# A change to a kernel

A Trainium2 kernel in raw Bass. Each change is traced through the code before it is run; then its result is given, and at the end why.

## The inputs

From the reference program:

~~~python
D_MODEL = 1024
BATCH = 1
SEQ = 256
DEPTH = 1
D_MIX = D_MODEL
D_LRU = D_MIX // 2
D_ATTN = D_MIX - D_LRU
N_LRU_BLOCKS = 8
LRU_BLOCK = D_LRU // N_LRU_BLOCKS
CONV_WIDTH = 4
LRU_C = 8.0
N_HEADS = 8
HEAD_DIM = D_ATTN // N_HEADS
MOBA_BLOCK = 256
MOBA_TOPK = 3
Q_CHUNK = 32
REL_BUCKETS = 32
REL_MAX_DIST = 128
N_GROUPS = 4
EXPERTS_PER_GROUP = 8
N_EXPERTS = N_GROUPS * EXPERTS_PER_GROUP
EXPERT_TOPK = 2
D_EXPERT = 256
MOE_ROWS = 128
LN_EPS = 1e-5
DEEPNORM_ALPHA = (2.0 * DEPTH) ** 0.25
DEEPNORM_BETA = (8.0 * DEPTH) ** -0.25
N_MOD = 6
D_IN_PROJ = 2 * D_LRU + 3 * D_ATTN
DEPTH_2 = 4
N_MIXERS = 3
N_SUB = 3
NORM_EPS = 1e-6
D_FF = 2816
MACARON_W = 0.5
N_A = (DEPTH_2 + 2) // 3
N_B = (DEPTH_2 + 1) // 3
N_C = DEPTH_2 // 3
N_A_VRES = max(N_A - 1, 0)
RW_HEAD = 64
RW_HEADS = D_MODEL // RW_HEAD
RW_DECAY_LORA = max(32, int(round(1.8 * D_MODEL ** 0.5 / 32)) * 32)
RW_AAA_LORA = max(32, int(round(1.8 * D_MODEL ** 0.5 / 32)) * 32)
RW_GN_EPS = 64e-5
MB_GROUPS = 8
def setup_inputs(seed=0):
    out = dict(first_inputs(seed))
    for name, value in second_inputs(seed + 1).items():
        if name != "x":
            out[name + "_2"] = value
    return out
def setup_inputs(seed=0):
    import zlib
    import numpy as np
    out = dict(_drawn_inputs(seed))
    spreads = {}
    factors = {'b_ada': 3.141,
     'conv_b': 7.651,
     'w_gate_a': 2.778,
     'b_gate_a': 8.0,
     'b_gate_x': 8.0,
     'norm_lru_g': 8.0,
     'norm_attn_g': 8.0,
     'b_router_group': 8.0,
     'b_router_expert': 26.595,
     'rw_w1_2': 8.0,
     'rw_w2_2': 8.0,
     'rw_a0_2': 6.151,
     'rw_k_k_2': 3.685,
     'rw_k_a_2': 3.339,
     'rw_ln_w_2': 5.434,
     'rw_ln_b_2': 8.0,
     'rw_v0_2': 64.0,
     'rw_v1_2': 21.52,
     'mb_conv_b_2': 7.457,
     'mb_D_2': 3.614,
     'mb_norm_g_2': 4.056,
     'sw_q_norm_2': 8.0,
     'sw_k_norm_2': 8.0,
     'sw_sinks_2': 64.0,
     'rw_v2_2': 8.0}
    for name, (base, spread) in spreads.items():
        noise = np.random.default_rng([zlib.crc32(name.encode()), seed]).standard_normal(out[name].shape)
        drawn = base * np.exp(spread * noise) if base else spread * noise
        out[name] = jnp.asarray(drawn.astype(out[name].dtype))
    for name, factor in factors.items():
        out[name] = (out[name] * factor).astype(out[name].dtype)
    return out
~~~

## The kernel

This version passes the check below. Parts that the changes do not touch are left out, as marked.

~~~python
from contextlib import ExitStack
import numpy as np
import concourse.bass as bass
from concourse import mybir
P = 128
SEQ = 256
D = 1024
KC = D // P
D_LRU, D_ATTN = 512, 512
HEADS_A, HEAD = 8, 64
REL_BUCKETS, REL_MAX_DIST = 32, 128
N_GROUPS, PER_GROUP = 4, 8
# ... lines 13 to 25 left out
SLOTS, UNIT = 4, 6144
LEVELS = 6
HALF = P // 2
# ... lines 29 to 111 left out
    rows, at = [], 0
# ... lines 113 to 179 left out
    place, at = {}, 0
# ... lines 181 to 188 left out
        at, n = place[name]
# ... lines 190 to 214 left out
    at, n = place["router_b"]
# ... lines 216 to 222 left out
    place, at = {}, 0
# ... lines 224 to 231 left out
        at, n = place[name]
# ... lines 233 to 237 left out
    row, col = i[:, None] % HALF, np.arange(HALF)[None, :]
# ... lines 239 to 268 left out
        self.sem = nc.semaphore(name).__enter__()
        self.before = 0
        self.made = 0
    def count(self, n):
        self.made += n
        return n
    def at(self, k):
        return self.before + k
# ... lines 277 to 280 left out
        self.rows, _ = stream_rows(place, fill)
# ... lines 282 to 284 left out
        at = nc.sbuf_base
        self.ring = sb("ring", [P, SLOTS, UNIT])
        self.ring_split = [nc.alloc_sbuf_tensor_at(f"ring_split{q}", [P, UNIT], mybir.dt.float32r, offset=at + 4 * UNIT * q)
                           for q in range(SLOTS)]
        at = nc.sbuf_base
        self.bufs = sb("bufs", [P, 10, 2048])
# ... lines 291 to 295 left out
        at = nc.sbuf_base
        self.w_spare = nc.alloc_sbuf_tensor("w_spare", [P, D], mybir.dt.float32r)
        self.spare = nc.alloc_sbuf_tensor_at("spare", [P, D], F32, offset=at)
        self.consts = sb("consts_sb", [P, const_plan()[0]["band"][0]])
        self.cols = sb("cols_sb", [P, column_plan()[1]])
        self.mod = sb("mod", [P, 9 * KC])
        self.mod_sums = sb("mod_sums", [P, 9 * KC])
# ... lines 303 to 311 left out
        self.psum = nc.alloc_psum_tensor("banks", [P, 8, 512], F32)
# ... lines 313 to 319 left out
    def split_buf(self, i, n=1):
        return self.bufs_split[:, i:i + n, :].rearrange("p b (c t) -> p (b c) t", t=SEQ)
    def weight_slots(self, i):
        return [self.bufs_split[:, i, 0:D], self.bufs_split[:, i, D:2 * D], self.w_spare[:]]
    def const(self, name):
        at, n = const_plan()[0][name]
        return self.consts[:, at:at + n]
    def load_const(self, sync, name, dst):
        at, n = const_plan()[0][name]
# ... lines 329 to 331 left out
    def col(self, name):
        at, n = column_plan()[0][name]
        return self.cols[:, at:at + n]
    def event(self, name):
        if name not in self.names:
            self.names[name] = Event(self.nc, name)
        return self.names[name]
# ... lines 339 to 360 left out
        unit, at, n, _ = self.place[key]
# ... lines 362 to 372 left out
    def project(self, pe, key, rhs, out, done=None, kcs=KC, m=P, arrived=None):
        w = self.weights(pe, key).rearrange("p (k m) -> p k m", k=kcs)
        for k in range(kcs):
            if arrived:
                pe.wait_ge(arrived.sem, arrived.at(k + 1))
            last = pe.matmul(out, w[:, k, :], rhs(k), start=(k == 0), stop=(k == kcs - 1))
        self.used(pe, key, last, done)
def weight_high(core, act, b, key, slots, done):
    if b < core.split_early:
        return
    high = core.event("w_high")
    unit, at, n, _ = core.place[key]
    act.wait_ge(core.loaded[unit % SLOTS].sem, 16 * (unit // SLOTS + 1))
    if b >= len(slots):
        act.wait_ge(done.sem, done.at(b - len(slots) + 1))
    act.activation(slots[b % len(slots)], core.ring[:, unit % SLOTS, at:at + n], ACT.Copy).then_inc(high.sem, high.count(1))
def weight_low(core, dve, b, key, slots):
    if b < core.split_early:
        return
    high, low = core.event("w_high"), core.event("w_low")
    unit, at, n, _ = core.place[key]
    dve.wait_ge(high.sem, high.at(b + 1 - core.split_early))
    dve.tensor_tensor(core.ring_split[unit % SLOTS][:, at:at + n], core.ring[:, unit % SLOTS, at:at + n],
                      slots[b % len(slots)].bitcast(F32), ALU.subtract).then_inc(low.sem, low.count(1))
def weight_parts(core, b, key, slots, kcs=KC):
    unit, at, n, _ = core.place[key]
# ... lines 399 to 404 left out
def project_split(core, pe, b, key, slots, x, out, done, kcs=KC):
    low = core.event("w_low")
    w = weight_parts(core, b, key, slots, kcs)
    if b >= core.split_early:
        pe.wait_ge(low.sem, low.at(b + 1 - core.split_early))
    for k in range(kcs):
        last = three_products(pe, out, [part[:, k, :] for part in w], [part[:, k, :] for part in x], k == 0, k == kcs - 1)
    core.used(pe, key, last, done)
def project_first_pair(core, pe, keys, slots, x, bank, arrived, done, kcs=KC, per=1):
    low = core.event("w_low")
# ... lines 415 to 440 left out
        def _(sync):
            s = core.event("stored")
            sync.dma_start(out.rearrange("(c p) t -> p c t", p=P), core.x[:]).then_inc(s.sem, s.count(16))
            sync.wait_ge(s.sem, s.at(16))
    core.end_stage()
def ada_quarter(core, dve, q, slot, c_row, into):
    done = core.event("ada_step")
    w = slot[:, q * D:(q + 1) * D]
    dve.tensor_tensor_reduce(w, w, c_row, 1.0, 0.0, ALU.mult, ALU.add, into).then_inc(done.sem, 1)
FIRST_HALVES, SECOND_HALVES = 4, 4
def first_ada_stage(core, x_in, cent, squares):
    slots = [core.bufs[:, 4 + 2 * q:6 + 2 * q, :].rearrange("p b n -> p (b n)") for q in range(3)] + [core.ring[:, 2, 0:4 * D]]
    c_row = core.bufs[:, 3, D:2 * D]
# ... lines 454 to 457 left out
    with core.nc.Block() as block:
# ... lines 459 to 461 left out
        c_loaded, silu_ready, step = core.event("c_loaded"), core.event("c_silu"), core.event("ada_step")
# ... lines 463 to 483 left out
        def _(act):
            act.wait_ge(c_loaded.sem, c_loaded.at(16))
            act.activation(c_row, c_row, ACT.Silu).then_inc(silu_ready.sem, silu_ready.count(1))
            act.wait_ge(consts_loaded.sem, consts_loaded.at(16))
            act.activation(core.zeros[:].rearrange("p (a t) -> p a t", t=P), core.const("zeros").unsqueeze(1).to_broadcast([P, 4, P]), ACT.Copy)
            center_on_scalar(core, act, cent, squares, centered, squared)
            root_of_tokens(core, act)
            for h in range(HEADS_A):
                act.wait_ge(distances.sem, distances.at(h + 1))
                act.activation(rows[h // 4][:, (h % 4) * 512:(h % 4 + 1) * 512], bank(h), ACT.Copy)\
                    .then_inc(copied.sem, copied.count(1))
        @block.gpsimd
        def _(pool):
            pair_sums(core, pool, squares, squared, core.event("x_paired"), per=2)
# ... lines 498 to 519 left out
        def _(dve):
            def quarters(k):
# ... lines 522 to 539 left out
            link(dve.tensor_tensor(core.mod[:, 0:n], core.mod_sums[:, 0:n], core.col("b_ada")[:, 0:n], ALU.add))
# ... lines 541 to 544 left out
def pair_sums(core, pool, squares, squared, paired, per=1, offset=0, pairs=KC // 2):
# ... lines 546 to 549 left out
def token_sums(core, pe, rows, bank, arrived, summed, n=KC, per=1, first=0):
# ... lines 551 to 567 left out
def spread_tokens(core, pe, column, bank, spread, at=0):
# ... lines 569 to 575 left out
        at = t * heads + 2 * c
# ... lines 577 to 585 left out
def root_of_tokens(core, act, turn=0, n=2):
# ... lines 587 to 589 left out
def inverse_root_of_tokens(core, dve, bank, count, eps, turn=0, n=2):
# ... lines 591 to 600 left out
    def __init__(self, core, kind, squares, bank, eps=NORM_EPS, turn=0):
        self.core, self.kind, self.squares, self.bank, self.eps, self.turn = core, kind, squares, bank, eps, turn
# ... lines 603 to 608 left out
        core = self.core
# ... lines 610 to 649 left out
def center_stage(core, cent, squares, gain, shift, dst, pre=None, then=None):
# ... lines 651 to 653 left out
        after = NextNorm(core, then, squares, 6, turn=1) if then else None
        center_paired = core.event("center_paired")
        @block.tensor
        def _(pe):
            inverse = core.event("inverse")
            token_sums(core, pe, squares[:, 0:KC:2, :], 4, center_paired, summed, n=KC // 2)
            pe.wait_ge(inverse.sem, inverse.at(1))
            spread_tokens(core, pe, 2, ROOT_BANK, spread)
            if after:
                after.on_tensor(pe)
        @block.scalar
        def _(act):
            center_on_scalar(core, act, cent, squares, centered, squared)
            root_of_tokens(core, act)
            for c in range(KC):
                apply_shift(core, act, dst, cent, shift, c, shifted)
                if c and then == "root":
                    after.square(act, c - 1)
            if then == "root":
                after.square(act, KC - 1)
                root_of_tokens(core, act, turn=1)
        @block.gpsimd
        def _(pool):
            pair_sums(core, pool, squares, squared, center_paired, per=2)
            if after:
                after.on_gpsimd(pool)
# ... lines 680 to 698 left out
        def _(pe):
            inverse = core.event("inverse")
            token_sums(core, pe, squares, 4, squared, summed, n=n)
            token_sums(core, pe, squares, 6, squared, summed, n=n, first=n)
            pe.wait_ge(inverse.sem, inverse.at(1))
            for q in range(2):
                spread_tokens(core, pe, 2 + 2 * q, ROOT_BANK, spread, at=q * SEQ)
        @block.scalar
        def _(act):
            for c in range(KC):
                act.activation(squares[:, c, :], rows[:, c, :], ACT.Square).then_inc(squared.sem, squared.count(1))
            root_of_tokens(core, act, n=4)
        @block.vector
        def _(dve):
            dve.wait_ge(summed.sem, summed.at(2))
            inverse_root_of_tokens(core, dve, 4, float(n * P), LN_EPS, n=4)
            dve.wait_ge(spread.sem, spread.at(2))
            for c in range(KC):
                dve.scalar_tensor_tensor(rows[:, c, :], rows[:, c, :], gains[c // n][:, c % n:c % n + 1],
                                         core.psum[:, ROOT_BANK, (c // n) * SEQ:(c // n + 1) * SEQ], ALU.mult, ALU.mult)
    core.end_stage()
def glu_stage(core, key, n, src, residual, ada=None, shift=None, early=0, pre=None, then=None, next_key=None, ahead=None):
# ... lines 721 to 727 left out
    after = NextNorm(core, then, core.buf(6), 0) if then else None
    next_early = 2 if next_key else 0
    with nc.Block() as block:
        y_done = core.event("glu_down_done")
        u_high, u_low, high, low, piece_used, act_done, h_ready, h_high, h_low = (core.event(s) for s in (
            "u_high", "u_low", "w_high", "w_low", "piece_used", "glu_silu", "glu_hidden", "h_high", "h_low"))
        kept = core.event("ada_kept")
        step, ada_loaded = core.event("ada_step"), [core.event(f"ada_loaded{q}") for q in range(4)]
        c_loaded, c_ready = core.event("c_loaded"), core.event("c_silu")
        layer, range0, ranges = ada or (0, 0, 0)
        half0 = 2 * (6 + 9 * layer + range0)
        ada_slot = core.bufs[:, 6:8, :].rearrange("p b n -> p (b n)")
        c_row = core.bufs[:, 9, 0:D]
# ... lines 741 to 765 left out
        def _(sync):
            if ranges:
                sync.dma_start(c_row, core.c_rows[1:2, :].to_broadcast([P, D])).then_inc(c_loaded.sem, c_loaded.count(16))
            core.load_ahead(sync, (key, n - 1))
        @block.tensor
        def _(pe):
# ... lines 772 to 775 left out
            def up_products(j, at, ada_half=None):
                if j >= 2:
                    pe.wait_ge(h_ready.sem, h_ready.at(at - 1))
                for b in range(4):
                    number, slot = up_piece(at, b), (b + 1) % 3
# ... lines 781 to 802 left out
            def down_products(j, at, last_unit=False):
                pe.wait_ge(h_low.sem, h_low.at(at))
                for f in range(2):
                    slot = (f + 1) % 3 if last_unit else (f + 2) % 3
# ... lines 807 to 907 left out
            def _(pool):
                after.on_gpsimd(pool)
        @block.vector
        def _(dve):
# ... lines 912 to 925 left out
            def sum_quarter(column, k, q):
                dve.wait_ge(ada_loaded[q].sem, ada_loaded[q].at(k * 16 + 16))
                ada_quarter(core, dve, q, ada_slot, c_row, column)
# ... lines 929 to 938 left out
            def unit(j, at, ada_half):
                def ada(q):
# ... lines 941 to 990 left out
            def ahead_low(b):
                key, slot = ahead[0][b], ahead[1][b]
                unit, at, size, _ = core.place[key]
                dve.wait_ge(high.sem, high.at(6 * n + b + 1))
                nc.vector.tensor_tensor(core.ring_split[unit % SLOTS][:, at:at + size], core.ring[:, unit % SLOTS, at:at + size],
                                        slot.bitcast(F32), ALU.subtract).then_inc(low.sem, 1)
            link = chain(core, dve, "dve")
            if pre:
                dve.wait_ge(step.sem, step.at(8 * ranges))
# ... lines 1000 to 1025 left out
    core.split_early = len(ahead[0]) if ahead else 0
# ... lines 1027 to 1036 left out
def first_projection_stage(core, rows, shift, raw, xc, y_act, qk, v_tok):
    raw_rows = raw[:, 0:4 * (SEQ + 3)].rearrange("p (c t) -> p c t", c=4)
    u = (core.split_buf(0), core.split_buf(9))
    slots, v_slots = core.weight_slots(8), [core.bufs_split[:, 4, :], core.bufs_split[:, 5 + 1, :]]
    keys = [("w_in", j) for j in range(16)]
    with core.nc.Block() as block:
        projected, raw_copied, u_high, u_low, convolved, summed = (
# ... lines 1044 to 1051 stand in the diff
        def v_piece(p, low=False):
            unit, at, n, _ = core.place[("w_v", p)]
# ... lines 1054 to 1064 stand in the diff
            sync.wait_ge(u_low.sem, u_low.at(KC))
            core.load_ahead(sync, ("gate_x", 0))
        @block.tensor
        def _(pe):
            project_first_pair(core, pe, keys[0:2], slots, u, core.psum[:, 0, :], u_low, projected)
            for b in range(2, 16):
                project_split(core, pe, b, keys[b], slots, u, pair(b // 2)[:, b % 2, :], projected)
            pe.wait_ge(raw_copied.sem, raw_copied.at(2))
            for p in range(2):
                pe.wait_ge(v_low.sem, v_low.at(p + 1))
                w = [part.rearrange("p (k m) -> p k m", k=KC) for part in (v_slots[p], v_piece(p, low=True))]
# ... lines 1076 to 1082 left out
        def _(act):
            def evacuate(g):
                act.wait_ge(projected.sem, projected.at(2 * g + 2))
                if g == 2:
                    act.wait_ge(rows_stored.sem, rows_stored.made)
                if g < 4:
# ... lines 1089 to 1095 stand in the diff
            for b in range(3, 16):
# ... lines 1097 to 1111 stand in the diff
            w = core.col("conv_w")
            n = 4 * FIRST_HALVES
            def convolve(g):
# ... lines 1115 to 1117 left out
                for k in range(4):
                    for c in (2 * g, 2 * g + 1):
                        tap, column = raw_rows[:, c, k:k + SEQ], w[:, 4 * k + c:4 * k + c + 1]
                        if k == 0:
                            last = dve.tensor_scalar(xc[:, c, :], tap, column, core.col("conv_b")[:, c:c + 1], ALU.mult, ALU.add)
                        else:
                            last = dve.scalar_tensor_tensor(xc[:, c, :], tap, column, xc[:, c, :], ALU.mult, ALU.add)
# ... lines 1125 to 1135 stand in the diff
                if c in (2, 4, 6):
                    weight_low(core, dve, c // 2 - 1, keys[c // 2 - 1], slots)
                if c:
                    split_low(core, dve, u[1], rows, u[0], shift, c - 1, u_high, u_low)
            split_low(core, dve, u[1], rows, u[0], shift, KC - 1, u_high, u_low)
            for b in range(3, 16):
# ... lines 1142 to 1160 stand in the diff
    neg, pos, e, t, z, sp, c8, nc8 = (s[:, 4 * k:4 * k + 4] for k in range(8))
    with core.nc.Block() as block:
# ... lines 1163 to 1167 left out
        def _(sync):
            for t in range(2):
                for h in range(HEADS_A):
                    src = bass.AP(core.scratch.tensor, h * 2 * SEQ + (SEQ - 1) - t * P, [[HEADS_A * 2 * SEQ - 1, P], [1, SEQ]])
                    sync.dma_start(bias[:, h, t, :], src).then_inc(read.sem, read.count(16))
            sync.wait_ge(read.sem, read.at(16 * 16))
        @block.tensor
        def _(pe):
            for g, key in enumerate(("gate_a", "gate_x")):
                w = core.weights(pe, (key, 0)).rearrange("p (c m) -> p c m", c=4)
                for c in range(4):
                    last = pe.matmul(bank(g)[:, c, :], w[:, c, :], xc[:, c, :], start=True, stop=True)
                core.used(pe, (key, 0), last, gate_sums)
# ... lines 1181 to 1217 left out
def attention_stage(core, heads, q, k, v, bias, out, s_buf, p_buf, pt_buf, sinks=None):
# ... lines 1219 to 1222 left out
    with core.nc.Block() as block:
# ... lines 1224 to 1285 left out
        def _(act):
            def exps(h):
# ... lines 1288 to 1290 left out
                for t in range(2):
                    if sinks is not None:
                        act.activation(stat(h, 3)[:, t:t + 1], sinks[:, h:h + 1], ACT.Exp, bias=stat(h, 1)[:, t:t + 1])
                    e = act.activation(p_buf(h)[:, t, :], s_buf(h)[:, t, :], ACT.Exp, bias=stat(h, 1)[:, t:t + 1],
                                       accum_out=stat(h, 2)[:, t:t + 1])
                e.then_inc(exped.sem, exped.count(1))
            def turned_copy(h):
# ... lines 1298 to 1300 left out
                act.activation(pt_buf(h), bank(1, h), ACT.Copy).then_inc(turned_sb.sem, turned_sb.count(1))
            def head_out(h):
                act.wait_ge(attended.sem, attended.at(h + 1))
                base = HEAD * (h % 2)
                act.activation(out(h), bank(2, h)[base:base + HEAD, 0, :], ACT.Copy).then_inc(stored.sem, stored.count(1))
# ... lines 1306 to 1315 left out
def first_output_stage(core, merged, residual, pre, c_row):
# ... lines 1317 to 1325 stand in the diff
            for k in range(count):
                if k >= 2:
                    sync.wait_ge(step.sem, step.at(4 * (k - 1)))
                sync.dma_start(slots[k % 2], core.ada[first + k, :, :]).then_inc(ada_loaded[k % 2].sem, ada_loaded[k % 2].count(16))
# ... lines 1330 to 1350 stand in the diff
                residual(dve, y, c).then_inc(after.ready.sem, after.ready.count(1))
            after.on_vector(dve)
    core.end_stage()
def output_stage(core, key, n, rows, high, low, slots, residual, pre, next_key=None):
    y = core.psum[:, 0:4, :].rearrange("p b (c t) -> p (b c) t", t=SEQ)
    after = NextNorm(core, "root", core.buf(9), 4)
# ... lines 1357 to 1359 left out
    keys = [(key, j) for j in range(KC)]
    with core.nc.Block() as block:
        projected, w_high, w_low, u_high, u_low = (core.event(s) for s in ("projected", "w_high", "w_low", "u_high", "u_low"))
# ... lines 1363 to 1365 left out
        def _(sync):
            core.load_ahead(sync, keys[-1])
        @block.tensor
        def _(pe):
            project_first_pair(core, pe, keys[0:2], slots, (high, low), core.psum[:, 0, :], u_low, projected, kcs=n, per=2)
            for b in range(2, KC):
                project_split(core, pe, b, keys[b], slots, (high, low), y[:, b, :], projected, kcs=n)
            after.on_tensor(pe)
        @block.scalar
        def _(act):
            for c in range(0, n, 2):
                act.activation(high[:, c:c + 2, :], rows[:, c:c + 2, :], ACT.Copy).then_inc(u_high.sem, u_high.count(1))
# ... lines 1378 to 1383 left out
            for b in range(next_early):
                act.activation(w_split[:, b, 0, :], piece(b), ACT.Copy).then_inc(w_high.sem, 1)
            after.on_scalar(act)
        @block.gpsimd
        def _(pool):
            after.on_gpsimd(pool)
        @block.vector
        def _(dve):
            link = chain(core, dve, "dve")
            pre(dve, link)
            for c in range(0, n, 2):
                dve.wait_ge(u_high.sem, u_high.at(c // 2 + 1))
                dve.tensor_tensor(low[:, c:c + 2, :], rows[:, c:c + 2, :], high[:, c:c + 2, :].bitcast(F32), ALU.subtract)\
                    .then_inc(u_low.sem, u_low.count(1))
# ... lines 1398 to 1401 left out
            for b in range(next_early):
                dve.wait_ge(w_high.sem, w_high.at(KC + b + 1))
                dve.tensor_tensor(w_split[:, b, 1, :], piece(b), w_split[:, b, 0, :].bitcast(F32), ALU.subtract).then_inc(w_low.sem, 1)
# ... lines 1405 to 1410 left out
def moe_stage(core, u, residual, gate):
# ... lines 1412 to 1418 left out
    at = 2 * n
# ... lines 1420 to 1432 left out
    over, group = tile(1, G), tile(1, 1)
# ... lines 1434 to 1440 left out
    ada_slot = core.bufs[:, 6:8, :].rearrange("p b n -> p (b n)")
    silu_a = [core.bufs[:, 8, q * SEQ:(q + 1) * SEQ] for q in range(2)]
    hidden = [core.bufs[:, 8, (2 + q) * SEQ:(3 + q) * SEQ] for q in range(2)]
    h_split = core.bufs_split[:, 8, 4 * SEQ:8 * SEQ].rearrange("p (j h n) -> p j h n", j=2, h=2)
    c_row = core.bufs[:, 9, 0:D]
    y_out = core.bufs[:, 9, D:2 * D]
# ... lines 1447 to 1449 left out
    little = core.psum[:, 2, :]
# ... lines 1451 to 1457 stand in the diff
        return 6 * j + 8 + f if j < units - 1 else 6 * units - 2 + f
# ... lines 1459 to 1466 left out
    def ada_quarters(step):
        return [q for q in (step - first_quarter,) if 0 <= q < quarters]
    with nc.Block() as block:
        routed, softened, soft_in, chosen, ranked, placed, weighted, slot_gated, index_ready = (core.event(x) for x in (
            "routed", "softened", "soft_in", "gate_ready", "gate_turned", "gate_sb", "mixed", "evacuated", "gate_stored"))
# ... lines 1472 to 1474 left out
        u_high, u_low, high, low, piece_used, act_done, h_ready, h_turned, h_high, h_low = (core.event(x) for x in (
# ... lines 1476 to 1485 stand in the diff
            core.group_base = sync.value_load(core.group_index[0:1, 0:1], min_val=0, max_val=G - 1) * E + core.rows[unit0]
            core.load_ahead(sync, ("moe", units - 1))
        @block.tensor
        def _(pe):
# ... lines 1490 to 1505 left out
            def up_products(j):
# ... lines 1507 to 1509 left out
                for b in range(4):
                    number = up_piece(j, b)
                    if e == 0 and b % 2 == 0:
                        pe.wait_ge(u_low.sem, u_low.at(2 * w + b // 2 + 1))
                    pe.wait_ge(low.sem, low.at(number + 1))
# ... lines 1515 to 1520 left out
            def down_products(j):
# ... lines 1522 to 1525 left out
                for f in range(2):
                    number = down_piece(j, f)
                    pe.wait_ge(low.sem, low.at(number + 1))
# ... lines 1529 to 1613 left out
        def _(act):
            def high_part(j, b, number):
                if number >= 4:
                    act.wait_ge(piece_used.sem, piece_used.at(number - 3))
                act.activation(w_high[number % 4], piece(j, b), ACT.Copy).then_inc(high.sem, high.count(1))
            def silu(j):
                act.wait_ge(piece_used.sem, piece_used.at(up_ends(j)))
                act.activation(silu_a[j % 2], up(j)[:, 0:D_EXPERT], ACT.Silu).then_inc(act_done.sem, act_done.count(1))
            def hidden_high(j):
# ... lines 1623 to 1625 left out
                act.activation(h_split[:, j % 2, 0, :], turned(j), ACT.Copy).then_inc(h_high.sem, h_high.count(1))
            def window_high(w):
                if w >= 2:
                    act.wait_ge(piece_used.sem, piece_used.at(up_ends(E * (w - 1) - 1)))
                for b in range(2):
                    act.wait_ge(gathered.sem, gathered.at(2 * w + b + 1))
                    act.activation(u_win[w % 2][:, 0, b * 512:(b + 1) * 512], core.psum[:, 6 + b, :], ACT.Copy)\
                        .then_inc(u_high.sem, u_high.count(1))
# ... lines 1634 to 1638 left out
            def copy_y(w):
# ... lines 1640 to 1642 left out
                for half in range(2):
                    act.activation(y_out[:, half * 512:(half + 1) * 512], y[:, half, :], ACT.Copy).then_inc(y_copied.sem, y_copied.count(1))
            def copy_places(w):
                act.wait_ge(places_turned.sem, places_turned.at(w + 1))
                if w:
                    act.wait_ge(scattered.sem, scattered.at(2 * w))
# ... lines 1649 to 1654 stand in the diff
                    last = act.activation(scaled_y[:, c * SEQ:(c + 1) * SEQ], core.psum[:, 6 + c // 2, (c % 2) * SEQ:(c % 2 + 1) * SEQ],
                                          ACT.Copy, scale=gate[:, 4 * q + c:4 * q + c + 1])
                last.then_inc(y_scaled.sem, y_scaled.count(1))
            def load_quarters(step_of):
# ... lines 1659 to 1665 stand in the diff
            act.wait_ge(core.loaded[unit0 % SLOTS].sem, 16 * (unit0 // SLOTS + 1))
# ... lines 1667 to 1670 left out
            act.activation(ge, ge, ACT.Exp).then_inc(softened.sem, softened.count(1))
            copy_tokens(1)
# ... lines 1673 to 1679 stand in the diff
                if j < units:
                    act.wait_ge(core.loaded[(unit0 + j) % SLOTS].sem, 16 * ((unit0 + j) // SLOTS + 1))
# ... lines 1682 to 1707 left out
        def _(pool):
            for i in range(2 * WINDOWS - 2):
                pool.wait_ge(y_scaled.sem, y_scaled.at(i + 1))
                rows = core.x[:, 4 * (i % 2):4 * (i % 2) + 4, :].rearrange("p c t -> p (c t)")
                pool.tensor_tensor(rows, rows, scaled_y, ALU.add).then_inc(x_added.sem, x_added.count(1))
        @block.vector
        def _(dve):
# ... lines 1715 to 1720 left out
            def low_part(j, b, number):
                dve.wait_ge(high.sem, high.at(number + 1))
                dve.tensor_tensor(low_piece(j, b), piece(j, b), w_high[number % 4].bitcast(F32), ALU.subtract)\
                    .then_inc(low.sem, low.count(1))
            def window_low(w):
                for b in range(2):
                    dve.wait_ge(u_high.sem, u_high.at(2 * w + b + 1))
                    part = slice(b * 512, (b + 1) * 512)
                    dve.tensor_tensor(u_win[w % 2][:, 1, part], core.psum[:, 6 + b, :], u_win[w % 2][:, 0, part].bitcast(F32), ALU.subtract)\
                        .then_inc(u_low.sem, u_low.count(1))
# ... lines 1731 to 1735 left out
            def hidden_low(j):
                dve.wait_ge(h_high.sem, h_high.at(j + 1))
                dve.tensor_tensor(h_split[:, j % 2, 1, :], turned(j), h_split[:, j % 2, 0, :].bitcast(F32), ALU.subtract)\
# ... lines 1739 to 1745 stand in the diff
                link(dve.memset(rank_g[:, k:k + 1], float(G - k)))
# ... lines 1747 to 1752 left out
            dve.tensor_tensor(ge, lg, bc(gtop, G), ALU.subtract).then_inc(soft_in.sem, soft_in.count(1))
# ... lines 1754 to 1777 left out
            dve.tensor_tensor(ed, m2, m1, ALU.subtract).then_inc(soft_in.sem, soft_in.count(1))
# ... lines 1779 to 1793 left out
            for j in range(1, units + 1):
# ... lines 1795 to 1809 left out
                for q in ada_quarters(j):
                    if q == 0:
# ... lines 1812 to 1817 stand in the diff
                    dve.wait_ge(y_done.sem, y_done.at(c // 2 + 1))
# ... lines 1819 to 1821 left out
def first_block(core, x_in):
    spare = core.ring[:, SLOTS - 1, 0:4096].rearrange("p (a c t) -> p a c t", a=2, t=SEQ)
    first_ada_stage(core, x_in, spare[:, 0, :, :], spare[:, 1, :, :])
    sh1, sc1, g1, sh2, sc2, g2 = (core.mod[:, v * KC:(v + 1) * KC] for v in range(6))
# ... lines 1826 to 1853 left out
def window_projection_stage(core, rows, shift, qk, v_tok, squares, gains):
    u = (core.split_buf(6), core.split_buf(0))
    slots, v_high_part = core.weight_slots(8), core.bufs_split[:, 3, :]
    keys = [("sw_qk", j) for j in range(12)]
    with core.nc.Block() as block:
        projected, u_high, u_low, v_high, v_low = (core.event(s) for s in ("projected", "u_high", "u_low", "v_high", "v_low"))
# ... lines 1860 to 1865 left out
        def slot(c):
            return core.psum[:, c // 2, (c % 2) * SEQ:(c % 2 + 1) * SEQ]
        def v_piece(low=False):
# ... lines 1869 to 1871 left out
        def _(sync):
            core.load_ahead(sync, ("sw_v", 0))
            core.load_const(sync, "band", core.bufs[:, 7, D:D + 2 * SEQ])
# ... lines 1875 to 1969 left out
def rwkv_wide_stage(core, n, h, dx, xs, outs, narrow_inputs, shift):
# ... lines 1971 to 1974 left out
    v, gate, first = outs[1], core.buf(3), core.buf(9)
    slots = core.weight_slots(8)
    keys = [(f"{name}{n}", j) for name in "rvk" for j in range(KC)]
    B = len(keys)
    narrow = core.narrow[0:32, 0, :]
    with core.nc.Block() as block:
        projected, evacuated, shifted, dx_ready, mixed, x_high, x_low, narrow_sums, narrow_ready, gated = (core.event(s) for s in (
            "projected", "evacuated", "norm_shifted", "dx_ready", "mixed", "x_high", "x_low", "narrow_sums", "narrow_ready", "gate_sums"))
        gate_ready, first_read, v_stored = core.event("gate_ready"), core.event("v_first_read"), core.event("v_first_stored")
# ... lines 1984 to 1988 left out
        def _(sync):
            core.load_ahead(sync, keys[-1])
        @block.gpsimd
        def _(pool):
            for c in range(KC):
                pool.wait_ge(shifted.sem, shifted.at(c + 1))
                pool.tensor_tensor(dx[:, c, 1:], h[:, c, :SEQ - 1], h[:, c, 1:], ALU.subtract)
                pool.tensor_scalar(dx[:, c, 0:1], h[:, c, 0:1], -1.0, None, ALU.mult)\
                    .then_inc(dx_ready.sem, dx_ready.count(1))
# ... lines 1998 to 2131 left out
        at = RW_HEADS - 2 - 2 * c
# ... lines 2133 to 2164 left out
        def _(sync):
            core.load_ahead(sync, None, core.place[(f"g2{n}", 1)][0] + SLOTS - 1)
            if n == 0:
                sync.wait_ge(sig["v_first_stored"].sem, sig["v_first_stored"].made)
        @block.gpsimd
        def _(pool):
            pool.memset(narrow[32:HEAD, 1, :], 0.0)
            made(pool.memset(narrow[HEAD:P, 1, :], 0.0), "padded")
# ... lines 2173 to 2373 left out
        wait = lambda eng, name, count: eng.wait_ge(sig[name].sem, sig[name].at(count))
# ... lines 2375 to 2611 left out
        def _(pool):
            for n in range(2):
                for level in range(1, LEVELS):
                    for g in both:
                        if level == 1:
                            wait(pool, "ab_sb", through(n, g))
                        if n or level > 1:
                            wait(pool, "level_x", level_through(n, g, level) - 2)
                        done(pool.tensor_tensor(masked[g], ab_[g], above[:, level, :].unsqueeze(1).to_broadcast([P, 8, HALF]), ALU.mult),
                             "level_mask")
# ... lines 2622 to 2727 left out
        def _(sync):
            core.load_ahead(sync, None, loads)
        @block.tensor
        def _(pe):
            for c in range(KC):
                last = sums_by_token(core, pe, squares, c, 5, RW_HEADS)
            last.then_inc(summed.sem, summed.count(1))
            pe.wait_ge(inverse.sem, inverse.at(1))
            for c in range(KC):
                spread_by_token(core, pe, root_bank(c), values, c, RW_HEADS).then_inc(spread.sem, spread.count(1))
        @block.scalar
        def _(act):
            def with_bias(q):
                for c in (2 * q, 2 * q + 1):
                    last = act.activation(bonus[:, c, :], bonus[:, c, :], ACT.Identity, bias=core.col(f"ln_b{n}")[:, c:c + 1])
                last.then_inc(bonus_ready.sem, bonus_ready.count(1))
            with_bias(0)
            act.wait_ge(scaled.sem, scaled.at(1))
            act.activation(values, values, ACT.Sqrt).then_inc(rooted.sem, rooted.count(1))
            for q in range(1, KC // 2):
                with_bias(q)
# ... lines 2749 to 2787 left out
    keys = [("mb_in", j) for j in range(2 * pairs)]
    raws = [raw[:, q * 2 * (SEQ + 3):(q + 1) * 2 * (SEQ + 3)].rearrange("p (c t) -> p c t", c=2) for q in range(3)]
    with core.nc.Block() as block:
        projected, evacuated, padded, convolved, u_high, u_low, first_tap = (
            core.event(s) for s in ("projected", "evacuated", "padded", "convolved", "u_high", "u_low", "first_tap"))
# ... lines 2793 to 2795 left out
        def _(sync):
            core.load_ahead(sync, ("mb_in", 2 * pairs))
# ... lines 2798 to 3131 left out
EARLY_RANGES = 4
# ... lines 3133 to 3136 left out
        made = (slice(0, EARLY_RANGES * KC), slice(EARLY_RANGES * KC, 9 * KC))[sub]
# ... lines 3138 to 3141 left out
def layer_ffn(core, i, s, early, next_key=None, ahead=None):
# ... lines 3143 to 3155 left out
    first = ("r0", "mb_in", "sw_qk", "r1")[i]
    layer_ffn(core, i, 0, early=2 if i else 0, ahead=([(first, 0), (first, 1)], core.weight_slots(8)[0:2]))
    (rwkv, mamba, window_attention)[i % 3](core, i)
    layer_ffn(core, i, 1, early=0 if i % 3 == 1 else 3, next_key=f"ffn{i + 1}0" if i + 1 < DEPTH_2 else None)
def build(nc, place, fill, parts, stream, ada, c_rows, cols, consts, rel_bias, x_in, out):
    core = Core(nc, stream, cols, consts, place, fill)
    core.rel_bias, core.ada = rel_bias, ada
    core.c_rows = c_rows
    core.scratch = nc.dram_tensor("bias_rows", (P, HEADS_A, 2 * SEQ), F32, kind="Internal").ap()
    core.v_first = nc.dram_tensor("v_first", (P, KC, SEQ), F32, kind="Internal").ap()
# ... lines 3166 to 3176 left out
    rows, count = stream_rows(place, fill)
    stream = np.zeros((count, P, UNIT), np.float32)
    weights = weight_arrays(inp)
    for key, (unit, at, n, _) in place.items():
# ... lines 3181 to 3198 left out
~~~

## The check

Each version is built for the chip and then run in the instruction-level simulator with its race detector on. The run must end, and the outputs must be finite and agree with the reference within bounds. A version can fail by a data race, a semaphore race, a deadlock, NaN or inf, wrong values, a read of memory that it has not written, or a refusal by the build. The simulator fills memory that was never written with NaN and refuses most reads of bytes that still belong to an earlier tile.

## Change 1, to the kernel above

~~~diff
--- before.py
+++ after.py
@@ -1044,8 +1044,10 @@
             core.event(s) for s in ("projected", "raw_copied", "u_high", "u_low", "convolved", "first_sums"))
         rows_stored = core.event("rows_stored")
         v_high, v_low = core.event("v_high"), core.event("v_low")
-        step, ada_loaded = core.event("ada_step"), [core.event(f"ada_rest_loaded{q}") for q in range(2)]
-        ada_slots = [core.bufs[:, 6 + q, :] for q in range(2)]
+        quarters = 4 * SECOND_HALVES
+        step, ada_product = core.event("ada_step"), core.event("ada_product")
+        ada_slots = [core.bufs[:, q, h * D:(h + 1) * D] for q, h in ((7, 0), (7, 1), (5, 1), (1, 1), (6, 0), (6, 1))]
+        ada_loaded = [core.event(f"ada_rest_loaded{q}") for q in range(len(ada_slots))]
         c_row = core.bufs[:, 3, D:2 * D]
         def pair(g):
             return core.psum[:, g, :].rearrange("p (c t) -> p c t", t=SEQ)
@@ -1054,11 +1056,10 @@
             return core.ring_split[unit % SLOTS][:, at:at + n] if low else core.ring[:, unit % SLOTS, at:at + n]
         @block.gpsimd
         def _(pool):
-            for k in range(2 * SECOND_HALVES):
-                if k >= 2:
-                    pool.wait_ge(step.sem, step.at(2 * (k - 1)))
-                pool.dma_start(ada_slots[k % 2], core.ada[FIRST_HALVES + k // 2, :, 2 * (k % 2) * D:2 * (k % 2 + 1) * D])\
-                    .then_inc(ada_loaded[k % 2].sem, ada_loaded[k % 2].count(16))
+            for s in range(quarters):
+                slot = s % len(ada_slots)
+                pool.wait_ge(ada_loaded[slot].sem, ada_loaded[slot].at(16 * (s // len(ada_slots) + 1)))
+                pool.tensor_tensor(ada_slots[slot], ada_slots[slot], c_row, ALU.mult).then_inc(ada_product.sem, ada_product.count(1))
         @block.sync
         def _(sync):
             core.load_ahead(sync, None, SLOTS - 1)
@@ -1089,7 +1090,26 @@
                     act.activation(y_act[:, 2 * g - 4:2 * g - 2, :], pair(g), ACT.Gelu_apprx_tanh)
                 else:
                     act.activation(qk[:, 2 * g - 8:2 * g - 6, :], pair(g), ACT.Copy)
+            def load_quarter(s):
+                slot = s % len(ada_slots)
+                if s >= len(ada_slots):
+                    act.wait_ge(step.sem, step.at(s - len(ada_slots) + 1))
+                act.dma_start(ada_slots[slot], core.ada[FIRST_HALVES + s // 4, :, (s % 4) * D:(s % 4 + 1) * D])\
+                    .then_inc(ada_loaded[slot].sem, ada_loaded[slot].count(16))
+            def sum_quarter(s):
+                slot = s % len(ada_slots)
+                act.wait_ge(ada_product.sem, ada_product.at(s + 1))
+                act.activation(ada_slots[slot], ada_slots[slot], ACT.Copy, accum_out=core.mod_sums[:, n + s:n + s + 1])\
+                    .then_inc(step.sem, step.count(1))
+                if s and s - 1 + len(ada_slots) < quarters:
+                    load_quarter(s - 1 + len(ada_slots))
+            n = 4 * FIRST_HALVES
+            for s in (0, 1, 2, 4, 5):
+                load_quarter(s)
             for c in range(KC):
+                if c == 6:
+                    act.wait_ge(rows_stored.sem, rows_stored.made)
+                    load_quarter(3)
                 apply_shift(core, act, u[0], rows, shift, c, u_high)
                 if c in (0, 2, 4):
                     weight_high(core, act, c // 2, keys[c // 2], slots, projected)
@@ -1097,15 +1117,18 @@
                 weight_high(core, act, b, keys[b], slots, projected)
                 if b % 2 == 0 and b >= 8:
                     evacuate(b // 2 - 2)
+                sum_quarter(b - 3)
             for p in range(2):
                 unit = core.place[("w_v", p)][0]
                 act.wait_ge(core.loaded[unit % SLOTS].sem, 16 * (unit // SLOTS + 1))
                 if p == 0:
                     act.wait_ge(convolved.sem, convolved.at(2))
                 else:
-                    act.wait_ge(step.sem, step.at(8 * SECOND_HALVES // 2))
+                    act.wait_ge(step.sem, step.at(12))
                 act.activation(v_slots[p], v_piece(p), ACT.Copy).then_inc(v_high.sem, v_high.count(1))
+                sum_quarter(13 + p)
                 evacuate(6 + p)
+            sum_quarter(15)
         @block.vector
         def _(dve):
             link = chain(core, dve, "dve")
@@ -1125,11 +1148,6 @@
                     if k < 3:
                         link(last)
                 last.then_inc(convolved.sem, convolved.count(1))
-            def sum_pair(k):
-                dve.wait_ge(ada_loaded[k % 2].sem, ada_loaded[k % 2].at(16 * (k // 2 + 1)))
-                for q in range(2):
-                    at = n + 2 * k + q
-                    ada_quarter(core, dve, q, ada_slots[k % 2], c_row, core.mod_sums[:, at:at + 1])
             link(dve.memset(raw_rows[:, :, 0:3], 0.0))
             for c in range(KC):
                 apply_root(core, dve, rows, rows, core.gain, c)
@@ -1142,19 +1160,16 @@
                 weight_low(core, dve, b, keys[b], slots)
                 if b in (4, 6):
                     convolve(b // 2 - 2)
-                if 7 <= b < 7 + 2 * SECOND_HALVES:
-                    sum_pair(b - 7)
-            step.made += 8 * SECOND_HALVES // 2
             for p in range(2):
                 dve.wait_ge(v_high.sem, v_high.at(p + 1))
                 dve.tensor_tensor(v_piece(p, low=True), v_piece(p), v_slots[p].bitcast(F32), ALU.subtract)\
                     .then_inc(v_low.sem, v_low.count(1))
-            dve.wait_ge(step.sem, step.made)
-            m = n + 8 * SECOND_HALVES // 2
-            dve.tensor_tensor(core.mod[:, n:m], core.mod_sums[:, n:m], core.col("b_ada")[:, n:m], ALU.add)
             dve.wait_ge(projected.sem, projected.at(18))
             for t in range(2):
                 dve.tensor_copy(v_tok[:, t, :], core.psum[:, t, :])
+            dve.wait_ge(step.sem, step.at(quarters))
+            m = n + quarters
+            dve.tensor_tensor(core.mod[:, n:m], core.mod_sums[:, n:m], core.col("b_ada")[:, n:m], ALU.add)
     core.end_stage()
 def lru_stage(core, xc, y_act, out, r, i, a, th, u, bias):
     lam, s = core.col("lam"), core.small
@@ -1317,9 +1332,12 @@
     y = core.psum[:, 0:4, :].rearrange("p b (c t) -> p (b c) t", t=SEQ)
     after = NextNorm(core, "mean", None, 4)
     slots = [core.bufs[:, 4 + 2 * q:6 + 2 * q, :].rearrange("p b n -> p (b n)") for q in range(2)]
-    first, count = FIRST_HALVES + SECOND_HALVES, 12 - FIRST_HALVES - SECOND_HALVES
+    first, count = FIRST_HALVES + SECOND_HALVES, 10 - FIRST_HALVES - SECOND_HALVES
+    high, low, w_slots = core.split_buf(1), core.split_buf(0), core.weight_slots(2)
+    keys = [("w_out", j) for j in range(KC)]
     with core.nc.Block() as block:
         projected, step = core.event("projected"), core.event("ada_step")
+        u_high, u_low = core.event("u_high"), core.event("u_low")
         ada_loaded = [core.event(f"ada_loaded{q}") for q in range(2)]
         @block.sync
         def _(sync):
@@ -1330,21 +1348,39 @@
             core.load_ahead(sync, ("w_out", KC - 1))
         @block.tensor
         def _(pe):
-            for j in range(KC):
-                core.project(pe, ("w_out", j), lambda k: merged[:, k, :], y[:, j, :], projected)
+            project_first_pair(core, pe, keys[0:2], w_slots, (high, low), core.psum[:, 0, :], u_low, projected, per=2)
+            for b in range(2, KC):
+                project_split(core, pe, b, keys[b], w_slots, (high, low), y[:, b, :], projected)
             after.on_tensor(pe)
+        @block.scalar
+        def _(act):
+            for c in range(0, KC, 2):
+                act.activation(high[:, c:c + 2, :], merged[:, c:c + 2, :], ACT.Copy).then_inc(u_high.sem, u_high.count(1))
+                if c in (0, 2):
+                    weight_high(core, act, c // 2, keys[c // 2], w_slots, projected)
+            for b in range(2, KC):
+                weight_high(core, act, b, keys[b], w_slots, projected)
         @block.vector
         def _(dve):
             link = chain(core, dve, "dve")
             pre(dve, link)
+            for c in range(0, KC, 2):
+                dve.wait_ge(u_high.sem, u_high.at(c // 2 + 1))
+                dve.tensor_tensor(low[:, c:c + 2, :], merged[:, c:c + 2, :], high[:, c:c + 2, :].bitcast(F32), ALU.subtract)\
+                    .then_inc(u_low.sem, u_low.count(1))
+                if c in (0, 2):
+                    weight_low(core, dve, c // 2, keys[c // 2], w_slots)
+            weight_low(core, dve, 2, keys[2], w_slots)
             for k in range(count):
                 dve.wait_ge(ada_loaded[k % 2].sem, ada_loaded[k % 2].at(16 * (k // 2 + 1)))
                 for q in range(4):
                     at = 4 * (first + k) + q
                     ada_quarter(core, dve, q, slots[k % 2], c_row, core.mod_sums[:, at:at + 1])
+                    if 4 * k + q < KC - 3:
+                        weight_low(core, dve, 4 * k + q + 3, keys[4 * k + q + 3], w_slots)
             step.made += 4 * count
             dve.wait_ge(step.sem, step.made)
-            dve.tensor_tensor(core.mod[:, 4 * first:6 * KC], core.mod_sums[:, 4 * first:6 * KC], core.col("b_ada")[:, 4 * first:6 * KC], ALU.add)
+            dve.tensor_tensor(core.mod[:, 4 * first:5 * KC], core.mod_sums[:, 4 * first:5 * KC], core.col("b_ada")[:, 4 * first:5 * KC], ALU.add)
             for c in range(KC):
                 if c % 2 == 0:
                     dve.wait_ge(projected.sem, projected.at(c + 2))
@@ -1451,7 +1487,9 @@
     y = core.psum[:, 4:6, :]
     y_all = core.psum[:, 4:8, :].rearrange("p b (c t) -> p (b c) t", t=SEQ)
     after = NextNorm(core, "mean", None, 0)
-    first_quarter, quarters = 2, 4 * 2 * EARLY_RANGES
+    gate_quarters = KC
+    first_quarter, quarters = 1, gate_quarters + 4 * 2 * EARLY_RANGES
+    gate_c_row = core.spare[:]
     def up_piece(j, b):
         return 6 * j - 2 + b if j else b
     def down_piece(j, f):
@@ -1476,10 +1514,11 @@
             "u_high", "u_low", "w_high", "w_low", "piece_used", "glu_silu", "glu_hidden", "norm_applied", "h_high", "h_low"))
         y_done = core.event("glu_down_done")
         step, ada_loaded = core.event("ada_step"), [core.event(f"ada_loaded{q}") for q in range(4)]
-        c_loaded, c_ready = core.event("c_loaded"), core.event("c_silu")
+        c_loaded, c_ready, gate_ready = core.event("c_loaded"), core.event("c_silu"), core.event("gate_range")
         @block.sync
         def _(sync):
             core.load_ahead(sync, ("router", 0))
+            sync.dma_start(gate_c_row, core.c_rows[0:1, :].to_broadcast([P, D])).then_inc(c_loaded.sem, c_loaded.count(16))
             sync.dma_start(c_row, core.c_rows[1:2, :].to_broadcast([P, D])).then_inc(c_loaded.sem, c_loaded.count(16))
             core.load_ahead(sync, None, unit0 + N_EXPERTS)
             sync.wait_ge(index_ready.sem, index_ready.at(1))
@@ -1649,6 +1688,8 @@
                 act.activation(places_t, core.psum[:, 6, 0:SEQ], ACT.Copy).then_inc(places_copied.sem, places_copied.count(1))
             def scale_y(w, q):
                 act.wait_ge(scattered.sem, scattered.at(2 * w + q + 1))
+                if w == 0 and q == 0:
+                    act.wait_ge(gate_ready.sem, gate_ready.at(1))
                 if w or q:
                     act.wait_ge(x_added.sem, x_added.at(2 * w + q))
                 for c in range(4):
@@ -1659,7 +1700,7 @@
                 for q in ada_quarters(step_of):
                     if q >= 4:
                         act.wait_ge(step.sem, step.at(q - 3))
-                    act.dma_start(ada_slot[:, (q % 4) * D:(q % 4 + 1) * D], core.ada[12 + q // 4, :, (q % 4) * D:(q % 4 + 1) * D])\
+                    act.dma_start(ada_slot[:, (q % 4) * D:(q % 4 + 1) * D], core.ada[10 + q // 4, :, (q % 4) * D:(q % 4 + 1) * D])\
                         .then_inc(ada_loaded[q % 4].sem, ada_loaded[q % 4].count(16))
             for ahead in range(3):
                 load_quarters(first_quarter + ahead)
@@ -1673,7 +1714,8 @@
             window_high(0)
             act.wait_ge(soft_in.sem, soft_in.at(2))
             act.activation(ed, ed, ACT.Exp).then_inc(softened.sem, softened.count(1))
-            act.wait_ge(c_loaded.sem, c_loaded.at(16))
+            act.wait_ge(c_loaded.sem, c_loaded.at(32))
+            act.activation(gate_c_row, gate_c_row, ACT.Silu)
             act.activation(c_row, c_row, ACT.Silu).then_inc(c_ready.sem, c_ready.count(1))
             for j in range(1, units + 1):
                 v, e = divmod(j, E)
@@ -1739,7 +1781,15 @@
                     .then_inc(h_low.sem, h_low.count(1))
             def sum_quarter(q):
                 dve.wait_ge(ada_loaded[q % 4].sem, ada_loaded[q % 4].at(16 * (q // 4 + 1)))
-                ada_quarter(core, dve, q % 4, ada_slot, c_row, core.mod_sums[:, q:q + 1])
+                if q < gate_quarters:
+                    ada_quarter(core, dve, q % 4, ada_slot, gate_c_row, core.mod_sums[:, 5 * KC + q:5 * KC + q + 1])
+                else:
+                    at = q - gate_quarters
+                    ada_quarter(core, dve, q % 4, ada_slot, c_row, core.mod_sums[:, at:at + 1])
+                if q == gate_quarters - 1:
+                    dve.wait_ge(step.sem, step.at(gate_quarters))
+                    dve.tensor_tensor(core.mod[:, 5 * KC:6 * KC], core.mod_sums[:, 5 * KC:6 * KC], core.col("b_ada")[:, 5 * KC:6 * KC], ALU.add)\
+                        .then_inc(gate_ready.sem, gate_ready.count(1))
             for k in range(E):
                 link(dve.memset(rank[:, k:k + 1], float(E - k)))
             for k in range(G):
@@ -1812,6 +1862,7 @@
                         dve.wait_ge(c_ready.sem, c_ready.at(1))
                     sum_quarter(q)
             step.made += quarters
+            dve.wait_ge(gate_ready.sem, gate_ready.at(1))
             dve.wait_ge(x_added.sem, x_added.at(2 * WINDOWS - 2))
             for c in range(KC):
                 if c % 2 == 0:
~~~

### Trace

1. The diff, hunk by hunk.
 - Projection, names: six half-buffer `ada_slots` (buffers 7, 5b, 1b, 6), six `ada_rest_loaded` events, and a new `ada_product`.
 - Projection, Pool: its DMAs are replaced by in-place products with `c_row`.
 - Projection, Scalar: gains `load_quarter` and `sum_quarter`; the v piece 1 wait becomes `step.at(12)`.
 - Projection, Vector: `sum_pair` is removed, and the `mod` add moves after the `v_tok` copies.
 - `first_output_stage`: `count` goes from 4 to 2. The product is split into high in buffer 1, low in buffer 0, and weights in buffer 2 plus `w_spare`.
 - `moe_stage`: 40 quarters starting at step 1, the gate row in `core.spare`, and event `gate_range`.

2. Projection slots by hand. Initial loads are s = 0, 1, 2, 4, 5; s = 3 follows at c == 6. `sum_quarter(1)` loads 6 into slot 0 after `step.at(1)`, so product 0 and sum 0 are finished. `sum_quarter(5)` loads 10 into slot 4 after `step.at(5)`. `sum_quarter(10)` loads 15 into slot 3 after `step.at(10)`. At s = 11, 16 < 16 fails. All sixteen quarters are loaded once, and each reload waits for the sum of its predecessor.

3. Pool waits. For s = 0 the wait is 16, for s = 6 it is 32 on slot 0, and for s = 15 it is 48 on slot 3. The loads per slot are 3, 3, 3, 3, 2, 2, which agrees. Each semaphore has one DMA in flight, so different DMAs cannot fill the count. The Pool operands are SBUF only, which is legal; the issuing queue is Scalar, which may start DMAs.

4. Does the Scalar queue lock up? The loop b = 3..15 sums 0..12, then 13, 14 and 15. `sum_quarter(0)` needs product 1 from Pool, which needs only its DMA. Pool reaches s = 3 only after that load, which Scalar issues at c == 6, before any sum. `rows_stored` was made in an earlier stage. `weight_high(3)` needs `projected` 1, whose producers do not wait on sums that come later. No cycle is visible.

5. Could buffer 6 be overwritten early? `v_slots[1]` is buffer 6 (`5 + 1`). Slots 4 and 5 carry s = 4, 5, 10, 11. `act.wait_ge(step.sem, step.at(12))` covers s = 0..11, and no sixteenth quarter exists. The reduction from all sixteen quarters to twelve is exact.

6. Halves 1b and 5b. The table rows being stored may lie in buffer 1; slot 3 is (1, 1), and it is loaded only after `act.wait_ge(rows_stored.sem, rows_stored.made)`. Is `raw` in buffer 5? Its 4 * 259 = 1036 columns would spill 12 columns into 5b. The wait `convolved.at(2)` before writing buffer 4 suggests that `raw` sits in buffer 4. The call giving `raw`, `xc`, `y_act`, `qk` and `v_tok` is left out, so their buffers cannot be confirmed.

7. Removed Vector wait: `step.made` used to precede the `v_tok` copies. Now the copies wait only for `projected.at(18)`, and the add waits for `step.at(quarters)` = 16. `mod_sums` columns 16..31 are written by the Scalar accumulator, whose instruction increments `step`. The writes are complete before columns 16..31 are added.

8. First output, ranges. first = 8 and count = 2 give quarters 32..39, and the add covers `4 * first:5 * KC` = 32..40. Ranges 3 and 4 (sh2, sc2) end at 40, so the next normalization has its columns. Range 5 is left to the expert stage.

9. First output, split work. Vector lowers b = 0 and 1 at c = 0 and 2, then b = 2, then 4 * k + q + 3 = 3, 4, 5, 6 at k = 0 and 7 at k = 1, q = 0. Eight in all. Scalar's `weight_high(3)` reuses buffer 2a after `projected.at(1)`, and `weight_high(7)` waits for `projected.at(5)`. The tensor side takes `u_low` in four increments with `per=2`, as `output_stage` does with the same helper. Operands go through float32r views, and the low part subtracts a `bitcast(F32)` high. The buffer of `merged` is left out; a clash with buffers 0, 1 or 2 cannot be tested.

10. PSUM there: the first pair fills bank 0, and the residual reads after `projected.at(c + 2)`, so both halves of a bank are finished before Vector reads it. The Trainium skill says that two engines collide on one bank and quadrant; the pairwise wait keeps them apart.

11. Expert stage, loop length. Steps must reach 40. The passing code had first 2 with 32 quarters, so it reached step 33; with E = 8 and whole windows, `units` is at least 40. The last quarter q = 39 falls at j = 40, within `range(1, units + 1)`.

12. Expert stage, loads. `ada[10 + q // 4]` gives halves 10 and 11 for q = 0..7, columns 40..47, then half 12 at q = 8 with column 0. The prologue loads q = 0, 1, 2. The call inside the loop is left out; if it follows `first_quarter`, q = 3 comes at j = 1, while a literal offset would skip it and Vector would hang. Nothing printed decides this.

13. The two condition rows. Two DMAs add 32 to `c_loaded`, and `c_loaded.at(32)` waits for both, so the shared count is safe. `c_ready` follows the second Silu only. Is the first one finished? Both run on Scalar, whose queue the Trainium skill's ScalarE, VectorE and GpSimdE description calls strict FIFO, and the increment is on the later instruction's completion. Vector waits for `c_ready` at q == 0, before its first read of `gate_c_row`.

14. `core.spare` aliases `w_spare`. The printed previous user, the output stage, ends with `core.end_stage()`. Whether the expert stage's own lists use it is left out; if `scaled_y` does, its first write waits for `gate_ready`, which follows all eight gate reads.

15. Gate order. At q == 7 Vector waits for `step.at(8)`, adds, and increments `gate_ready`. `scale_y(0, 0)` needs the scatter of window 0, which needs `down_products(7)`, whose pieces number 6 * 7 + 8 = 50 and 51, lowered after unit 8's up pieces. Vector's q = 7 belongs to j = 8, with its load waiting only for `step.at(4)`. Vector's own residual waits too: `dve.wait_ge(gate_ready.sem, gate_ready.at(1))`.

16. Weighing. No printed line gives a fault. The riskiest new access is the Scalar DMA reload of the six half-buffers during projection, closed by `act.wait_ge(step.sem, step.at(s - len(ada_slots) + 1))`, and for buffer 6 by `step.at(12)`. What remains are unseen buffer placements and the unseen in-loop quarter load. The forecast is that the version will pass.

Verdict before the run: it passes the check (chance of passing: 73 in 100).

### Result

The version passed the check. It also gave the right result on a Trainium2 chip.

## Why change 1 passed

A near version failed with a data race:

~~~text
RaceCondition: Single-core race (core 0)
WRITE(bufs) without proper synchronization with prior op READ(bufs) that updates rows_stored to 16, but this WRITE only waited on rows_stored >= 0. Both are SDMA packets (numbered per (queue, engine) ring, over the whole run, in the order their producers registered them): prior is packets on HWDGE queue of SP (qSPDynamicHW) engines 0,1,2,3,4,5,6,7,8,9,10,11,12,13,14,15 (#12 on engine 0); current is packets on HWDGE queue of Activation (qActDynamicHW) engines 0,1,2,3,4,5,6,7,8,9,10,11,12,13,14,15 (#2 on engine 0): different DMA queues, and nothing but a waited semaphore orders packets across qu [cut]
[cut]
~~~

From that version to this one:

~~~diff
--- before.py
+++ after.py
@@ -1047,5 +1047,5 @@
         quarters = 4 * SECOND_HALVES
         step, ada_product = core.event("ada_step"), core.event("ada_product")
-        ada_slots = [core.bufs[:, q, h * D:(h + 1) * D] for q, h in ((7, 0), (7, 1), (1, 1), (5, 1), (6, 0), (6, 1))]
+        ada_slots = [core.bufs[:, q, h * D:(h + 1) * D] for q, h in ((7, 0), (7, 1), (5, 1), (1, 1), (6, 0), (6, 1))]
         ada_loaded = [core.event(f"ada_rest_loaded{q}") for q in range(len(ada_slots))]
         c_row = core.bufs[:, 3, D:2 * D]
@@ -1105,7 +1105,10 @@
                     load_quarter(s - 1 + len(ada_slots))
             n = 4 * FIRST_HALVES
-            for s in range(len(ada_slots)):
+            for s in (0, 1, 2, 4, 5):
                 load_quarter(s)
             for c in range(KC):
+                if c == 6:
+                    act.wait_ge(rows_stored.sem, rows_stored.made)
+                    load_quarter(3)
                 apply_shift(core, act, u[0], rows, shift, c, u_high)
                 if c in (0, 2, 4):
~~~

The easiest place to break is the first fill of half-buffer `(1, 1)`. A DMA on the SP queue is still reading `bufs` when the Scalar queue may start loading ada quarters. In this version `(1, 1)` is slot 3. The opening loads are `for s in (0, 1, 2, 4, 5)`, and slot 3 is filled only at `c == 6`, after `act.wait_ge(rows_stored.sem, rows_stored.made)`.

The near version had `(1, 1)` as slot 2 and loaded all six slots at once, with no such wait. Its message reports a write on the Activation queue against a prior read on the SP queue that raises `rows_stored` to 16, the writer having waited only for `rows_stored >= 0`. The message names only `bufs`. The other five half-buffers are still first loaded here without that wait, and this version passes, so the write that raced was the load of `(1, 1)`. Packet #2 on engine 0 fits the third load if the count starts at 0.

The deciding rule is in the message and in the Trainium skill's DMA page: different queues give no order, and only a waited completion semaphore does. The kernel before the change put its ada slots in buffers 6 and 7, and its printed wait on this event stood before the `g == 2` evacuation.

Later fills of slot 3 follow `step.at(s - len(ada_slots) + 1)`.

The trace in hindsight. The forecast was right. Step 6 decided it by quoting the `rows_stored` wait, though only as "may lie in buffer 1". Step 16 instead named the reloads as riskiest; the near version failed on a first load.

Step 5 is false in "no sixteenth quarter exists": `quarters` is 4 * 4 = 16, and the sixteenth is s = 15, in slot 3. Slots 4 and 5 end at s = 10 and 11, so its conclusion stands.

Step 13 draws completion order from "strict FIFO". The page says that of the queues, and does not state there that Scalar instructions complete in order.

Steps 6, 9, 12 and 14 rested on left-out lines; step 11's "at least 40" was a guess, since `units` is not printed. The pass settles these doubts for the simulator, and the separate chip run gave the right result.

To carry over. When a change moves DMA landing slots into a buffer that an earlier DMA on another queue may still be reading, check that the first fill, as well as the reloads, comes after a wait for that reader's full completion count.
